# A change to a kernel

A Trainium2 kernel in Tile for eight cores. Each change is traced through the code before it is run; then its result is given, and at the end why.

## The inputs

From the reference program:

~~~python
D_MODEL = 1024
BATCH = 1
SEQ = 512
DEPTH = 2
HEAD_DIM = 64
SWA_HEADS = 6
SWA_KV_HEADS = 2
SWA_GROUP = SWA_HEADS // SWA_KV_HEADS
SWA_WINDOW = 128
DIL_WINDOWS = (128, 512, 2048)
DIL_RATES = (1, 4, 16)
DIL_GROUPS = 3
DIL_HEADS_PER_GROUP = 2
DIL_HEADS = DIL_GROUPS * DIL_HEADS_PER_GROUP
MEM_HEADS = 4
MEM_LEN = 256
N_BUCKETS = 32
MAX_DISTANCE = 2048
SELF_HEADS = SWA_HEADS + DIL_HEADS
FFN_DIM = 2816
BLOCK = 128
N_BRANCH = 3
N_SANDWICH = 6
EPS = 1e-6
A_Q = SWA_HEADS * HEAD_DIM
A_KV = SWA_KV_HEADS * HEAD_DIM
B_W = DIL_HEADS * HEAD_DIM
C_W = MEM_HEADS * HEAD_DIM
P_IN = A_Q + 2 * A_KV + 3 * B_W + C_W
kernel_name = "hybrid_swa_dilated_memory_macaron_block"
_drawn_inputs = setup_float32
def setup_float32(seed: int = 0) -> dict:
    key = jax.random.key(0)
    ks = jax.random.split(key, 20)
    f32 = jnp.float32
    def nrm(k, shape, fan_in):
        return jax.random.normal(k, shape, f32) * (fan_in ** -0.5)
    return {
        "x": jax.random.normal(ks[0], (BATCH, SEQ, D_MODEL), f32),
        "mem": jax.random.normal(ks[1], (BATCH, MEM_LEN, D_MODEL), f32),
        "rel_bias": 0.5 * jax.random.normal(ks[2], (N_BUCKETS, SELF_HEADS), f32),
        "norm_gain": 1.0 + 0.05 * jax.random.normal(ks[3], (DEPTH, N_SANDWICH, D_MODEL), f32),
        "mem_norm_gain": 1.0 + 0.05 * jax.random.normal(ks[4], (DEPTH, D_MODEL), f32),
        "w_ffn1_in": nrm(ks[5], (DEPTH, D_MODEL, 2 * FFN_DIM), D_MODEL),
        "w_ffn1_out": nrm(ks[6], (DEPTH, FFN_DIM, D_MODEL), FFN_DIM),
        "w_in": nrm(ks[7], (DEPTH, D_MODEL, P_IN), D_MODEL),
        "sinks": 0.5 * jax.random.normal(ks[8], (DEPTH, SWA_HEADS), f32),
        "w_mem_kv": nrm(ks[9], (DEPTH, D_MODEL, 2 * C_W), D_MODEL),
        "w_gate": nrm(ks[10], (DEPTH, D_MODEL, N_BRANCH * D_MODEL), D_MODEL),
        "b_gate": 0.01 * jax.random.normal(ks[11], (DEPTH, N_BRANCH, D_MODEL), f32),
        "w_br_a": nrm(ks[12], (DEPTH, A_Q, D_MODEL), A_Q),
        "w_br_b": nrm(ks[13], (DEPTH, B_W, D_MODEL), B_W),
        "w_br_c": nrm(ks[14], (DEPTH, C_W, D_MODEL), C_W),
        "w_o": nrm(ks[15], (DEPTH, D_MODEL, D_MODEL), D_MODEL),
        "w_ffn2_in": nrm(ks[16], (DEPTH, D_MODEL, 2 * FFN_DIM), D_MODEL),
        "w_ffn2_out": nrm(ks[17], (DEPTH, FFN_DIM, D_MODEL), FFN_DIM),
    }
def setup_float32(seed=0):
    import zlib
    import numpy as np
    out = dict(_drawn_inputs(seed))
    spreads = {}
    factors = {'sinks': 5.46, 'b_gate': 8.0}
    for name, (base, spread) in spreads.items():
        noise = np.random.default_rng([zlib.crc32(name.encode()), seed]).standard_normal(out[name].shape)
        drawn = base * np.exp(spread * noise) if base else spread * noise
        out[name] = __import__('jax').numpy.asarray(drawn.astype(out[name].dtype))
    for name, factor in factors.items():
        out[name] = (out[name] * factor).astype(out[name].dtype)
    return out
def setup_inputs():
    return {k: jnp.asarray(v).astype(jnp.bfloat16) for k, v in setup_float32(0).items()}
~~~

## The kernel

This version passes the check below. Parts that the changes do not touch are left out, as marked.

~~~python
import numpy as np
from contextlib import ExitStack
from concourse import mybir, bass
BF = mybir.dt.bfloat16
F32 = mybir.dt.float32
ALU = mybir.AluOpType
ACT = mybir.ActivationFunctionType
AX = mybir.AxisListType
EPS = 1e-6
NEG = -1e30
RG = [list(range(8))]
H = 352
MT = [(0, 128), (128, 128), (256, 96)]
DEPTH = 2
TOP, LEN = 511, 1024
def input_shard_spec():
    A = ("core_a", "core_b", "hbm")
    return {
        "w_ffn1_out": (None, A, None),
        "w_ffn2_out": (None, A, None),
        "w_gate": (None, None, A),
# ... lines 22 to 27 stand in the diff
    large = max_exact + (np.log(d / np.float32(max_exact)) / np.float32(np.log(2048 / max_exact))
                         * np.float32(16)).astype(np.int32)
    large = np.minimum(large, 31)
    return np.where(dist < max_exact, dist, large)
def _onehot(valid):
    oh = np.zeros((33, LEN), np.float32)
    for u in range(LEN):
# ... lines 35 to 40 left out
def _consts():
# ... lines 42 to 48 left out
    ], axis=1).astype(bf)
    idx = np.arange(128)
    ident = np.eye(128, dtype=np.float32)
    flip = np.zeros((128, 128), np.float32)
    flip[idx, (idx // 32) * 32 + 31 - idx % 32] = 1.0
# ... lines 54 to 56 left out
    return oh, np.concatenate([ident, flip, perm], axis=1).astype(bf), pair
def kernel(tc, ins, outs):
    nc = tc.nc
    out = outs[0]
    oh_np, id_np, pair_np = _consts()
    oh_d = nc.inline_tensor(oh_np, name="c_onehot")
    id_d = nc.inline_tensor(id_np, name="c_ident")
# ... lines 64 to 69 stand in the diff
        wp = es.enter_context(tc.sbuf_pool(name="wts", bufs=1))
        fw = es.enter_context(tc.sbuf_pool(name="ffnw", bufs=2))
        xp = es.enter_context(tc.sbuf_pool(name="xchg", bufs=1))
        wk = es.enter_context(tc.sbuf_pool(name="work", bufs=1))
        pp = es.enter_context(tc.psum_pool(name="mm", bufs=3))
        pt = es.enter_context(tc.psum_pool(name="tp", bufs=1))
        def mmt(h, shape=(128, 512), dt=F32):
            return pp.tile(list(shape), dt, name=f"mm{h}", tag=f"mm{h}")
        def tpt(h, shape, dt=BF):
            return pt.tile(list(shape), dt, name=f"tp{h}", tag=f"tp{h}")
        def wt(h, name, shape, dt, bufs=1):
            return wk.tile(list(shape), dt, name=f"{name}{h}", tag=f"{name}{h}", bufs=bufs)
        x, xbs = [], []
        for h in range(2):
            xb = wt(h, "xb", (128, 256), BF)
            src = ins["x"][0, bass.ds(pid * 32 + 256 * h, 32), :].rearrange("t (f c) -> (t f) c", f=4)
# ... lines 86 to 89 left out
        ident, flip, perm = idf[:, 0:128], idf[:, 128:256], idf[:, 256:384]
# ... lines 91 to 99 left out
        def pace(inst, n=1):
            for _ in range(n):
                if pending:
                    d = pending.pop(0)()
                    tc.add_manual_dep(d.ins, inst.ins.name, DEP, reason="pace weight loads")
        def queue_load(o, i):
            pending.append(lambda: nc.sync.dma_start(out=o, in_=i))
        def load_ffn(l, which):
            win, wout = ins[f"w_ffn{which}_in"], ins[f"w_ffn{which}_out"]
            wi = fw.tile([128, 8, 2, H], BF, name="wi", tag="wi")
            src = win[l].rearrange("(k p) (two n) -> p k two n", p=128, two=2)
            for k in range(8):
                queue_load(wi[:, k], src[:, k, :, bass.ds(pid * H, H)])
            wo = fw.tile([128, 3, 1024], BF, name="wo", tag="wo")
            for m, (o, n) in enumerate(MT):
# ... lines 115 to 130 stand in the diff
                queue_load(br[64 * hh:64 * hh + 64, 0:3, :],
                           ins["w_br_a"][l, 192 * hh:192 * hh + 192, :].rearrange("(i d) n -> d i n", d=64))
            b = ins["w_br_b"][l].rearrange("(k p) n -> p k n", p=128)
            for k in range(3):
                queue_load(br[:, 3 + k, :], b[:, k])
            b = ins["w_br_c"][l].rearrange("(k p) n -> p k n", p=128)
            for k in range(2):
                queue_load(br[:, 6 + k, :], b[:, k])
            o = wp.tile([128, 8, 1024], BF, name="w_o", tag="w_o")
            src = ins["w_o"][l].rearrange("(k p) n -> p k n", p=128)
            for k in range(8):
                queue_load(o[:, k], src[:, k])
            return br, o
        ffn_w = load_ffn(0, 1)
# ... lines 145 to 148 left out
        ones128 = cp.tile([128, 128], BF, name="ones128")
# ... lines 150 to 152 left out
        Qbs = []
# ... lines 154 to 164 left out
        nc.tensor.transpose(gps[:], grow[:], ident[0:104, 0:104])
        gT = cp.tile([128, 104], F32, name="gT")
        nc.vector.tensor_copy(gT[:], gps[:])
        def rstd_of(src, eps, h):
            junk = wt(h, "junk", (128, 256), BF)
            ss = wt(h, "ss", (128, 1), F32)
            nc.scalar.activation(junk[:], src, ACT.Square, accum_out=ss[:])
            p = tpt(h, (128, 1), F32)
            nc.tensor.matmul(p[:], lhsT=pairm[:], rhs=ss[:], start=True, stop=True)
            v = wt(h, "var", (128, 1), F32)
            nc.vector.tensor_scalar_add(v[:], p[:], eps)
# ... lines 176 to 183 stand in the diff
            for j in range(2):
                nc.tensor.transpose(tp[:, j, :], xn[:, 128 * j:128 * j + 128], ident)
            hT = wt(h, "hT", (128, 8, 32), BF)
            c0 = (l * 6 + i) * 8
            nc.vector.tensor_tensor(
                out=hT[:].rearrange("p (f j) t -> p j f t", f=4),
                in0=tp[:].rearrange("p j (f t) -> p j f t", f=4),
# ... lines 191 to 203 stand in the diff
                inc = 0
                for (dst, src, kind, pat) in pairs:
                    inc += cc.remote_dma_broadcast_einops(dst, src, remote_sem=s, sizes={"j": 8} if "(j p)" in pat else None, **{kind: pat})
                cc.wait_inc(s, inc, acquire=[p[0] for p in pairs])
        def gather_h(hT, h):
# ... lines 209 to 219 stand in the diff
                    last = nc.tensor.matmul(dst[0:n], lhsT=wi[:, k, two, o:o + n], rhs=hg[:, :, k, :],
                                            start=(k == 0), stop=(k == 7), skip_group_check=True)
                pace(last)
            def glu(pa, pb, n, m0, nm):
                t = wt(h, "glu", (128, 512), F32)
                w = 256 * nm
                nc.scalar.activation(t[0:n, 0:w], pa[0:n, 0:w], ACT.Tanh, scale=0.5)
                nc.vector.scalar_tensor_tensor(out=t[0:n, 0:w], in0=t[0:n, 0:w], scalar=1.0, in1=pa[0:n, 0:w],
                                               op0=ALU.add, op1=ALU.mult)
                nc.vector.tensor_tensor(out=hid[0:n, m0:m0 + nm, :].rearrange("p m t -> p (m t)"), in0=t[0:n, 0:w],
                                        in1=pb[0:n, 0:w], op=ALU.mult)
            pa, pb = mmt(h), mmt(h)
# ... lines 232 to 245 stand in the diff
                    o, n = MT[m]
                    for s in range(2):
                        c = 32 * (2 * s2 + s)
                        for f in range(4):
                            last = nc.tensor.matmul(po[32 * f:32 * f + 32, s, :], lhsT=hid[0:n, m, c:c + 32],
                                                    rhs=wo[0:n, m, 256 * f:256 * f + 256], start=(m == 0 and s == 0), stop=(m == 2),
                                                    tile_position=(0, 32 * f), skip_group_check=True)
                return last
            def done(po, s2):
                if s2 % 2:
                    nc.vector.tensor_copy(part[:, 2 * s2:2 * s2 + 2, :], po[:])
                else:
                    nc.scalar.copy(part[:, 2 * s2:2 * s2 + 2, :], po[:])
# ... lines 259 to 285 stand in the diff
                vs = wt(ty % 2, "glu", (6, LEN), BF)
                for c in range(0, LEN, 512):
                    pv = mmt(1)
                    nc.tensor.matmul(pv[0:n, :], lhsT=relb[:, h0:h1], rhs=scr[0:33, ty * LEN + c:ty * LEN + c + 512],
                                     start=True, stop=True)
                    nc.vector.tensor_copy(vs[0:n, c:c + 512], pv[0:n, :])
                nc.sync.dma_start(out=vec_d[h0:h1, :], in_=vs[0:n, :])
            for h in range(2):
                nk = 256 * (h + 1)
                b = cp.tile([128, 3, nk], BF, name=f"bias{h}")
                for i in range(3):
                    for part_, (h0, hs) in enumerate(((i, 3), (6 + 2 * i, 1))):
                        for a in range(2):
                            base = vec_d[h0 + hs * a, bass.ds(TOP - 31 - 256 * h - pid * 32, nk)]
# ... lines 300 to 316 stand in the diff
            for mt in range(2):
                mb = scr[:, 3072 + 1024 * mt:4096 + 1024 * mt]
                mn = scr[:, 5120 + 1024 * mt:6144 + 1024 * mt]
                nc.sync.dma_start(out=mb, in_=ins["mem"][0, 128 * mt:128 * mt + 128, :])
                ss = wt(mt, "mss", (128, 1), F32)
                nc.scalar.activation(mn, mb, ACT.Square, accum_out=ss[:])
                r = wt(mt, "mr", (128, 1), F32)
                nc.vector.tensor_scalar(out=r[:], in0=ss[:], scalar1=1.0 / 1024, scalar2=EPS, op0=ALU.mult, op1=ALU.add)
# ... lines 325 to 340 left out
            for l in range(2):
                vc = cp.tile([128, 2, 256], BF, name=f"vc{l}")
# ... lines 343 to 348 left out
        gB = cp.tile([128, 2, 3, 256], BF, name="gB")
# ... lines 350 to 352 left out
        def prep_small():
            ng = ins["norm_gain"]
            for l in range(2):
                for f in range(4):
                    v = ng[l, :, 256 * f:256 * f + 256].rearrange("(i two) c -> two i c", two=2)[1]
                    nc.scalar.dma_start(out=gB[32 * f:32 * f + 32, l, :, :], in_=v.partition_broadcast(32))
            for l in range(2):
                nc.sync.dma_start(out=brow[3 * l:3 * l + 3, :],
                                  in_=ins["b_gate"][l].rearrange("i (k p) -> (i k) p", p=128)[bass.ds(pid * 3, 3), :])
            snk = cp.tile([64, 6], BF, name="snk")
            for l in range(2):
                for hh in range(2):
                    nc.sync.dma_start(out=snk[32 * hh:32 * hh + 32, 3 * l:3 * l + 3],
                                      in_=ins["sinks"][l, 3 * hh:3 * hh + 3].partition_broadcast(32))
            nc.vector.tensor_scalar_mul(nsink[:], snk[:], -1.0)
# ... lines 368 to 411 stand in the diff
                gp = mmt(h, (128, 256))
# ... lines 413 to 446 stand in the diff
                        last = nc.tensor.matmul(od[64 * hh:64 * hh + 64, 32 * pr:32 * pr + 32], lhsT=v_of(t)[:, 64 * hh:64 * hh + 64],
                                                rhs=PT[:, t, c0 + 32 * hh:c0 + 32 * hh + 32], start=(t == 0), stop=(t == nt - 1),
                                                tile_position=(0, 64 * hh), skip_group_check=True)
                return last
            def dens(dcol, cols):
                for hh in range(2):
                    for n_, c in enumerate(cols[hh]):
                        last = nc.tensor.matmul(od[64 * hh:64 * hh + 64, 256 + 32 * dcol:288 + 32 * dcol], lhsT=ones[:], rhs=c,
# ... lines 455 to 485 stand in the diff
            nc.vector.tensor_reduce(mj[64:128, :], negm[64:128, 0:3], axis=AX.X, op=ALU.min)
# ... lines 487 to 492 stand in the diff
            nc.scalar.activation(ek[0:64, :], ek[0:64, :], ACT.Exp)
            Ds = wt(h, "Ds", (128, 3, 64), BF)
            for i in range(3):
# ... lines 496 to 529 stand in the diff
            acc = wt(h, "glu", (128, 2, 256), F32)
            for b, (k0, k1) in enumerate(((0, 3), (3, 6), (6, 8))):
                bp = mmt(h, (128, 256))
                for t in range(8):
# ... lines 534 to 610 stand in the diff
            exchange([(xg[:], xo[:], "repeat", "R p c -> S p R c")], h)
            o = out[0, 256 * h:256 * h + 256, :].rearrange("(r t) c -> t r c", r=8)
# ... lines 613 to 615 stand in the diff
~~~

## The check

Each version is built for the chip and then run in the instruction-level simulator with its race detector on. The run must end, and the outputs must be finite and agree with the reference within bounds. A version can fail by a data race, a semaphore race, a deadlock, NaN or inf, wrong values, a read of memory that it has not written, or a refusal by the build. The simulator fills memory that was never written with NaN and refuses most reads of bytes that still belong to an earlier tile. Tile gives a tile its slot at its first write; tiles of one tag take their slots in the order in which the code first writes them, while other ready work may be reordered; a deadlock over slots is found when the kernel is built.

## Change 1, to the kernel above

~~~diff
--- before.py
+++ after.py
@@ -22,6 +22,11 @@
         "w_mem_kv": ("core_a", None, ("core_b", "hbm")),
         "mem_norm_gain": ("core_a", None),
     }
+def _take(g, n):
+    for _ in range(n):
+        if next(g, 1) is not None:
+            return
+        yield
 def _bucket(dist):
     max_exact = 16
     d = np.maximum(dist, 1).astype(np.float32)
@@ -64,6 +69,13 @@
     pr_d = nc.inline_tensor(pair_np, name="c_pair")
     vec_d = nc.dram_tensor("bias_vecs", [12, LEN], BF)
     pid = nc.sync.partition_id()
+    g3, g6 = (pid >= 3), (pid >= 6)
+    o_q1 = 128 * pid - 64 * ((pid >= 1) + (pid >= 2)) + 384 * g3 + 768 * g6
+    o_q2 = o_q1 + 192 - 128 * g3
+    o_kv = 128 * pid + 384 + 512 * (pid >= 1) - 896 * (pid >= 4) + 768 * (pid >= 5)
+    o_q1 = o_q1.with_bounds(min_val=0, max_val=1920)
+    o_q2 = o_q2.with_bounds(min_val=64, max_val=1984)
+    o_kv = o_kv.with_bounds(min_val=384, max_val=1664)
     DEP = mybir.DependencyInfo(mybir.DependencyClass.Sync, mybir.DependencyReason.DATA)
     with ExitStack() as es:
         cp = es.enter_context(tc.sbuf_pool(name="const", bufs=1))
@@ -115,16 +127,19 @@
                 queue_load(wo[0:n, m, :], wout[l, o:o + n, :])
             return wi, wo
         def load_in(l):
-            t = wp.tile([128, 8, 2048], BF, name="w_in", tag="w_in")
             src = ins["w_in"][l].rearrange("(k p) n -> p k n", p=128)
-            for k in range(8):
-                queue_load(t[:, k, 0:1024], src[:, k, 0:1024])
-                queue_load(t[:, k, 1024:2048], src[:, k, 1024:2048])
+            tq = wp.tile([128, 8, 2, 64], BF, name="w_q", tag="w_q", bufs=2)
+            tk = wp.tile([128, 8, 128], BF, name="w_kv", tag="w_kv", bufs=2)
+            for k in range(0, 8, 4):
+                queue_load(tk[:, k:k + 4], src[:, k:k + 4, bass.ds(o_kv, 128)])
+            for k in range(0, 8, 4):
+                for a, o in enumerate((o_q1, o_q2)):
+                    queue_load(tq[:, k:k + 4, a], src[:, k:k + 4, bass.ds(o, 64)])
             g = wp.tile([128, 8, 384], BF, name="w_g", tag="w_g", bufs=2)
             src = ins["w_gate"][l].rearrange("(k p) n -> p k n", p=128)
             for k in range(0, 8, 2):
                 queue_load(g[:, k:k + 2], src[:, k:k + 2])
-            return t, g
+            return tk, tq, g
         def load_out(l):
             br = wp.tile([128, 8, 1024], BF, name="w_br", tag="w_br")
             for hh in range(2):
@@ -176,8 +191,7 @@
             r = wt(h, "rstd", (128, 1), F32)
             nc.gpsimd.tensor_tensor(out=r[:], in0=v[:], in1=mhalf[:], op=ALU.pow)
             return r
-        def prenorm_T(l, i, h):
-            r = rstd_of(x[h][:], EPS, h)
+        def pre_T(r, l, i, h):
             xn = wt(h, "xn", (128, 256), BF)
             nc.vector.tensor_scalar_mul(xn[:], x[h][:], r[:])
             tp = tpt(h, (128, 2, 128))
@@ -191,13 +205,6 @@
                 in1=gT[:, c0:c0 + 8].rearrange("p (f j) -> p j f", f=4).unsqueeze(3).to_broadcast([128, 2, 4, 32]),
                 op=ALU.mult)
             return hT
-        def postnorm_add(y, l, ii, half, yscale, h):
-            r = rstd_of(y, EPS * yscale * yscale, h)
-            t = wt(h, "pn", (128, 256), F32)
-            nc.vector.scalar_tensor_tensor(out=t[:], in0=y, scalar=r[:], in1=gB[:, l, ii, :],
-                                           op0=ALU.mult, op1=ALU.mult)
-            nc.vector.scalar_tensor_tensor(out=x[h][:], in0=t[:], scalar=0.5 if half else 1.0, in1=x[h][:],
-                                           op0=ALU.mult, op1=ALU.add)
         def exchange(pairs, stream):
             with tc.collective(replica_groups=RG, shared_outs=[p[0] for p in pairs], sems=1, stream=stream) as cc:
                 (s,) = cc.sems
@@ -209,11 +216,10 @@
             hg = xp.tile([128, 8, 8, 32], BF, name=f"hg{h}", tag=f"hg{h}")
             exchange([(hg[:], hT[:], "repeat", "R p k t -> S p R k t")], h)
             return hg
-        def ffn_pre(l, which, h):
-            return gather_h(prenorm_T(l, 0 if which == 1 else 4, h), h)
-        def ffn_in(hg, wts, h):
+        def ffn_in(hg, wts, h, res):
             wi, wo = wts
             hid = wt(h, "hid", (128, 3, 256), BF)
+            res["hid"] = hid
             def proj(dst, two, m):
                 o, n = MT[m]
                 for k in range(8):
@@ -232,14 +238,18 @@
             for two, p in ((0, pa), (1, pb)):
                 for m in range(2):
                     proj(p[:, 256 * m:256 * m + 256], two, m)
-            glu(pa, pb, 128, 0, 2)
+                    if (two, m) == (1, 1):
+                        glu(pa, pb, 128, 0, 2)
+                    yield
             pa2, pb2 = mmt(h, (128, 256)), mmt(h, (128, 256))
             proj(pa2, 0, 2)
+            yield
             proj(pb2, 1, 2)
             glu(pa2, pb2, 96, 2, 1)
-            return hid
-        def ffn_out(hid, wts, h):
+            yield
+        def ffn_out(res, wts, h):
             wi, wo = wts
+            hid = res["hid"]
             part = xp.tile([128, 8, 256], BF, name=f"part{h}", tag=f"part{h}")
             def mms(po, s2, ms):
                 for m in ms:
@@ -259,27 +269,49 @@
             pos = [mmt(h, (128, 2, 256)) for _ in range(2)]
             for s2 in range(2):
                 mms(pos[s2], s2, (0, 1))
+                yield
             for s2 in range(2):
                 pace(mms(pos[s2], s2, (2,)))
                 done(pos[s2], s2)
+            yield
             for s2 in (2, 3):
                 po = mmt(h, (128, 2, 256))
                 pace(mms(po, s2, (0, 1, 2)))
                 done(po, s2)
+                if s2 == 2:
+                    yield
             recv = xp.tile([128, 8, 256], BF, name=f"recv{h}", tag=f"recv{h}")
             exchange([(recv[:], part[:], "rearrange", "R p S c -> S p R c")], h)
-            return recv
-        def ffn_post(recv, l, which, h):
+            res["recv"] = recv
+            yield
+        def norms(y, l, ii, half, yscale, nxt, h, res):
+            r = rstd_of(y, EPS * yscale * yscale, h)
+            yield
+            t = wt(h, "pn", (128, 256), F32)
+            nc.vector.scalar_tensor_tensor(out=t[:], in0=y, scalar=r[:], in1=gB[:, l, ii, :],
+                                           op0=ALU.mult, op1=ALU.mult)
+            nc.vector.scalar_tensor_tensor(out=x[h][:], in0=t[:], scalar=0.5 if half else 1.0, in1=x[h][:],
+                                           op0=ALU.mult, op1=ALU.add)
+            if nxt is None:
+                return
+            ln, i = nxt
+            r = rstd_of(x[h][:], EPS, h)
+            yield
+            res["hg"] = gather_h(pre_T(r, ln, i, h), h)
+            yield
+        def ffn_post(res, l, which, h, nxt):
+            recv = res["recv"]
             y = mmt(h, (128, 256))
             for r in range(8):
                 nc.tensor.matmul(y[:], lhsT=ident, rhs=recv[:, r, :], start=(r == 0), stop=(r == 7))
-            postnorm_add(y[:], l, 0 if which == 1 else 2, True, 2.0, h)
+            yield
+            yield from norms(y[:], l, 0 if which == 1 else 2, True, 2.0, nxt, h, res)
         bias = []
         def prep_bias():
             relb = cp.tile([33, 12], BF, name="relb")
             nc.vector.memset(relb[32:33, :], NEG)
             nc.sync.dma_start(out=relb[0:32, :], in_=ins["rel_bias"][:, :])
-            scr = wp.tile([128, 8192], BF, name="scr", tag="w_br")
+            scr = wp.tile([33, 4 * LEN], BF, name="scr")
             nc.sync.dma_start(out=scr[0:33, 0:4 * LEN], in_=oh_d[:, :])
             for ty, (h0, h1) in enumerate(((0, 6), (6, 8), (8, 10), (10, 12))):
                 n = h1 - h0
@@ -300,17 +332,11 @@
                             src = bass.AP(base.tensor, base.offset, [[1, 32], [1, nk]])
                             o0 = 64 * part_ + 32 * a
                             nc.sync.dma_start(out=b[o0:o0 + 32, i, :], in_=src)
-                bp = cp.tile([128, 3, nk], BF, name=f"biasp{h}")
-                for i in range(3):
-                    for a in range(h + 1):
-                        nc.gpsimd.tensor_copy(
-                            out=bp[:, i, 256 * a:256 * a + 256].rearrange("p (b r t) -> p b r t", b=2, r=8),
-                            in_=b[:, i, 256 * a:256 * a + 256].rearrange("p (r b t) -> p b r t", r=8, b=2))
-                bias.append((b, bp))
+                bias.append(b)
         memkv = cp.tile([128, 8, 256], BF, name="memkv")
         vcs = []
         def prep_mem():
-            scr = wp.tile([128, 8192], BF, name="scr2", tag="w_o")
+            scr = wp.tile([128, 7168], BF, name="scr2")
             memT = scr[:, 0:2048].rearrange("p (k m) -> p k m", k=8)
             mkv = scr[:, 2048:3072].rearrange("p (k n) -> p k n", k=8)
             nc.sync.dma_start(out=mkv, in_=ins["w_mem_kv"][0].rearrange("(k p) n -> p k n", p=128))
@@ -368,44 +394,30 @@
             bps = tpt(1, (128, 6))
             nc.tensor.transpose(bps[:], brow[:], ident[0:6, 0:6])
             nc.vector.tensor_scalar_mul(bT[:], bps[:], 0.5)
-        st = [dict(), dict()]
-        def mix_pre(l, h):
-            st[h]["hT"] = prenorm_T(l, 2, h)
-            st[h]["hg"] = gather_h(st[h]["hT"], h)
-        def mix_kv(l, h, w_in, n_pace):
-            s = st[h]
-            hT = s["hT"]
-            kvp = mmt(h, (128, 256))
-            for t, c in enumerate((384, 1024, 1152, 1280)):
-                for k in range(8):
-                    last = nc.tensor.matmul(kvp[:, 32 * t:32 * t + 32], lhsT=w_in[:, k, c:c + 128], rhs=hT[:, k, :],
-                                            start=(k == 0), stop=(k == 7), skip_group_check=True)
+        KV = xp.tile([128, 2, 8, 256], BF, name="KV")
+        Vt = xp.tile([128, 2, 2, 4, 128], BF, name="Vt")
+        def mix_kvq(s, h, w_kv, w_q):
+            hg = s["hg"]
+            kvp, qp = mmt(h, (128, 256)), mmt(h, (128, 256))
             for k in range(8):
-                for v, c in enumerate((512, 1408, 1536, 1664)):
-                    last = nc.tensor.matmul(kvp[32 * v:32 * v + 32, 128:256], lhsT=hT[:, k, :], rhs=w_in[:, k, c:c + 128],
-                                            start=(k == 0), stop=(k == 7), tile_position=(0, 32 * v), skip_group_check=True)
-            pace(last, n_pace)
+                last = nc.tensor.matmul(kvp[:], lhsT=w_kv[:, k, :], rhs=hg[:, :, k, :], start=(k == 0), stop=(k == 7))
+            pace(last)
             ks = wt(h, "ks", (128, 256), BF)
-            nc.vector.tensor_copy(ks[:], kvp[:])
-            exchange([(s["K"], ks[:, 0:128], "repeat", "R p c -> S p R c"),
-                      (s["V"], ks[:, 128:256], "repeat", "R (j p) c -> S (R p) j c")], h)
-            qp = mmt(h, (128, 8, 32))
-            for i in range(3):
-                for k in range(8):
-                    for hh in range(2):
-                        c = 192 * hh + 64 * i
-                        nc.tensor.matmul(qp[64 * hh:64 * hh + 64, i, :], lhsT=w_in[:, k, c:c + 64], rhs=hT[:, k, :],
-                                         start=(k == 0), stop=(k == 7), tile_position=(0, 64 * hh), skip_group_check=True)
-            for t, c in enumerate((640, 768, 896, 1792, 1920)):
-                for k in range(8):
-                    last = nc.tensor.matmul(qp[:, 3 + t, :], lhsT=w_in[:, k, c:c + 128], rhs=hT[:, k, :],
-                                            start=(k == 0), stop=(k == 7), skip_group_check=True)
-                if t % 2:
-                    pace(last, n_pace)
+            nc.scalar.copy(ks[:], kvp[:])
+            yield
+            for k in range(8):
+                last = nc.tensor.matmul(qp[:], lhsT=w_q[:, k].rearrange("p a c -> p (a c)"), rhs=hg[:, :, k, :],
+                                        start=(k == 0), stop=(k == 7))
+            pace(last)
+            qs = wt(h, "qs", (128, 8, 32), BF)
+            nc.vector.tensor_scalar_mul(qs[:].rearrange("p s t -> p (s t)"), qp[:], 0.125)
+            qr = xp.tile([128, 8, 32], BF, name=f"qr{h}", tag=f"qr{h}")
+            exchange([(KV[:, h], ks[:], "repeat", "R p c -> S p R c"),
+                      (qr[:], qs[:], "rearrange", "R p S t -> S p R t")], h)
             for hh in range(2):
-                nc.scalar.mul(out=Qbs[h][64 * hh:64 * hh + 64, :, hh, :], in_=qp[64 * hh:64 * hh + 64], mul=0.125)
-        def mix_gates(l, h, w_g, n_pace):
-            s = st[h]
+                nc.vector.tensor_copy(Qbs[h][64 * hh:64 * hh + 64, :, hh, :], qr[64 * hh:64 * hh + 64])
+            yield
+        def mix_gates(s, l, h, w_g):
             hg = s["hg"]
             gs = wt(h, "gs", (128, 8, 3, 32), BF)
             for j in range(3):
@@ -413,34 +425,34 @@
                 for k in range(8):
                     last = nc.tensor.matmul(gp[:], lhsT=w_g[:, k, 128 * j:128 * j + 128], rhs=hg[:, :, k, :],
                                             start=(k == 0), stop=(k == 7))
-                pace(last, n_pace)
+                pace(last)
                 t = wt(h, "glu", (128, 256), F32)
                 nc.scalar.activation(t[:], gp[:], ACT.Tanh, scale=0.5, bias=bT[:, 3 * l + j:3 * l + j + 1])
                 nc.vector.tensor_scalar(out=gs[:, :, j, :], in0=t[:].rearrange("p (r t) -> p r t", r=8), scalar1=0.5, scalar2=0.5,
                                         op0=ALU.mult, op1=ALU.add)
+                if j < 2:
+                    yield
             gr = xp.tile([128, 8, 96], BF, name=f"gr{h}", tag=f"gr{h}")
             exchange([(gr[:], gs[:].rearrange("p s j t -> p s (j t)"), "rearrange", "R p S c -> S p R c")], h)
             s["gr"] = gr
-        def attention(l, h, n_pace):
-            s = st[h]
+            yield
+        def attention(s, l, h):
             Qb = Qbs[h]
             nh = h + 1
             nk = 256 * nh
             q64 = [Qb[:, pr].rearrange("p a t -> p (a t)") for pr in range(8)]
-            Kg, Vg, Kp = st[0]["Kall"], st[0]["Vall"], st[0]["Kp"]
-            for kt in range(4):
-                nc.vector.tensor_copy(out=Kp[:, h, kt].rearrange("p b (r t) -> p b r t", r=8),
-                                      in_=Kg[:, h, :, kt, :].rearrange("p r (b t) -> p b r t", b=2))
             vc = vcs[l]
             negm = wt(h, "negm", (128, 4), BF)
-            sm = mmt(h, (128, 256))
-            for p_ in range(2):
-                nc.tensor.matmul(sm[64 * p_:64 * p_ + 64, :], lhsT=q64[6 + p_], rhs=memkv[:, 4 * l + p_, :],
-                                 start=True, stop=True, tile_position=(0, 64 * p_), skip_group_check=True)
-            nc.vector.tensor_reduce(negm[:, 3:4], sm[:], axis=AX.X, op=ALU.max, negate=True)
             D = wt(h, "D", (128, 4, 128), BF)
-            nc.vector.tensor_scalar_mul(D[:, 3, :], ident, negm[:, 3:4])
-            od = mmt(h)
+            PAIRS = [((i, 0), (3 + i, 1 + i)) for i in range(3)]
+            def scores(i):
+                sp = mmt(h, (128, nk))
+                nc.tensor.matmul(sp[:], lhsT=flip, rhs=bias[h][:, i, :], start=True, stop=False, skip_group_check=True)
+                for p_, (qi, kt) in enumerate(PAIRS[i]):
+                    last = nc.tensor.matmul(sp[64 * p_:64 * p_ + 64, :], lhsT=q64[qi], rhs=KV[:, 0:nh, kt, :],
+                                            start=False, stop=True, tile_position=(0, 64 * p_), skip_group_check=True)
+                nc.vector.tensor_reduce(negm[:, i:i + 1], sp[:], axis=AX.X, op=ALU.max, negate=True)
+                return last
             def pv(pr, v_of, PT, c0, nt):
                 for hh in range(2):
                     for t in range(nt):
@@ -455,31 +467,13 @@
                                                 start=(n_ == 0), stop=(n_ == len(cols[hh]) - 1),
                                                 tile_position=(0, 64 * hh), skip_group_check=True)
                 return last
-            stm = mmt(h, (128, 2, 128))
-            for t in range(2):
-                nc.tensor.matmul(stm[:, t, :], lhsT=ones128[:], rhs=D[:, 3, :], start=True, stop=False, skip_group_check=True)
-                for p_ in range(2):
-                    nc.tensor.matmul(stm[:, t, 64 * p_:64 * p_ + 64], lhsT=memkv[:, 4 * l + p_, 128 * t:128 * t + 128],
-                                     rhs=q64[6 + p_], start=False, stop=True, skip_group_check=True)
-            PTm = wt(h, "PTm", (128, 2, 128), BF)
-            nc.scalar.activation(PTm[:], stm[:], ACT.Exp)
+            for i in range(3):
+                pace(scores(i))
+                yield
+            sm = mmt(h, (128, 256))
             for p_ in range(2):
-                pv(6 + p_, lambda t: vc[:, t, 128 * p_:128 * p_ + 128], PTm, 64 * p_, 2)
-                dens(4 + p_, [[PTm[:, t, 64 * p_ + 32 * hh:64 * p_ + 32 * hh + 32] for t in range(2)] for hh in range(2)])
-            rd = wt(h, "rd", (128, 6, 32), F32)
-            oT = wt(h, "oT", (128, 8, 32), BF)
-            o3 = od[:, 0:256].rearrange("p (a t) -> p a t", a=8)
-            d3 = od[:, 256:448].rearrange("p (a t) -> p a t", a=6)
-            def rcp(a0, a1):
-                nc.vector.reciprocal(rd[:, a0:a1], d3[:, a0:a1])
-            for i in range(3):
-                sp = mmt(h, (128, nk))
-                nc.tensor.matmul(sp[:], lhsT=flip, rhs=bias[h][0][:, i, :], start=True, stop=False, skip_group_check=True)
-                for p_, (qi, kt) in enumerate(((i, 0), (3 + i, 1 + i))):
-                    nc.tensor.matmul(sp[64 * p_:64 * p_ + 64, :], lhsT=q64[qi],
-                                     rhs=Kg[:, 0:nh, :, kt, :].rearrange("p h r t -> p (h r) t"),
-                                     start=False, stop=True, tile_position=(0, 64 * p_), skip_group_check=True)
-                nc.vector.tensor_reduce(negm[:, i:i + 1], sp[:], axis=AX.X, op=ALU.max, negate=True)
+                nc.tensor.matmul(sm[64 * p_:64 * p_ + 64, :], lhsT=q64[6 + p_], rhs=memkv[:, 4 * l + p_, :],
+                                 start=True, stop=True, tile_position=(0, 64 * p_), skip_group_check=True)
             nm = wt(h, "nm", (128, 3), BF)
             nc.vector.tensor_tensor(out=nm[0:64, :], in0=negm[0:64, 0:3], in1=nsink[:, 3 * l:3 * l + 3], op=ALU.min)
             mj = wt(h, "mj", (128, 1), BF)
@@ -487,6 +481,14 @@
             nc.vector.tensor_copy(nm[64:128, :], mj[64:128, :].to_broadcast([64, 3]))
             for i in range(3):
                 nc.vector.tensor_scalar_mul(D[:, i, :], ident, nm[:, i:i + 1])
+            nc.vector.tensor_reduce(negm[:, 3:4], sm[:], axis=AX.X, op=ALU.max, negate=True)
+            nc.vector.tensor_scalar_mul(D[:, 3, :], ident, negm[:, 3:4])
+            vps = tpt(h, (128, 8, 128))
+            for t2 in range(2):
+                for v in range(4):
+                    nc.tensor.transpose(vps[:, 4 * t2 + v, :], KV[:, h, 4 + v, 128 * t2:128 * t2 + 128], ident)
+            nc.scalar.copy(Vt[:, h].rearrange("p a v c -> p (a v c)"), vps[:].rearrange("p v c -> p (v c)"))
+            yield
             ek = wt(h, "ek", (128, 3), F32)
             nc.gpsimd.memset(ek[64:128, :], 0.0)
             nc.vector.tensor_tensor(out=ek[0:64, :], in0=nm[0:64, :], in1=nsink[:, 3 * l:3 * l + 3], op=ALU.subtract)
@@ -496,34 +498,66 @@
                 nc.vector.tensor_scalar_mul(Ds[:, i, :], ident[:, 0:64], ek[:, i:i + 1])
             nt = 2 * nh
             PTs = []
-            for i in range(3):
+            def transposed(i):
                 sT = mmt(h, (128, nt, 128))
-                bv = bias[h][1][:, i, :].rearrange("p (t k) -> p t k", k=128)
                 for t in range(nt):
-                    hk, t2 = t // 2, t % 2
-                    nc.tensor.matmul(sT[:, t, :], lhsT=bv[:, t, :], rhs=flip, start=True, stop=False, skip_group_check=True)
-                    nc.tensor.matmul(sT[:, t, :], lhsT=ones128[:], rhs=D[:, i, :], start=False, stop=False, skip_group_check=True)
-                    for p_, (qi, kt) in enumerate(((i, 0), (3 + i, 1 + i))):
-                        last = nc.tensor.matmul(sT[:, t, 64 * p_:64 * p_ + 64], lhsT=Kp[:, hk, kt, t2, :],
-                                                rhs=q64[qi], start=False, stop=True, skip_group_check=True)
-                pace(last, n_pace)
+                    nc.tensor.matmul(sT[:, t, :], lhsT=bias[h][:, i, 128 * t:128 * t + 128], rhs=flip, start=True, stop=False,
+                                     skip_group_check=True)
+                    for p_, (qi, kt) in enumerate(PAIRS[i]):
+                        nc.tensor.matmul(sT[:, t, 64 * p_:64 * p_ + 64], lhsT=KV[:, t // 2, kt, 128 * (t % 2):128 * (t % 2) + 128],
+                                         rhs=q64[qi], start=False, stop=False, skip_group_check=True)
+                    last = nc.tensor.matmul(sT[:, t, :], lhsT=ones128[:], rhs=D[:, i, :], start=False, stop=True, skip_group_check=True)
+                pace(last)
                 PT = wt(h, "PT", (128, 4, 128), BF, bufs=3)
                 nc.scalar.activation(PT[:, 0:nt, :], sT[:], ACT.Exp)
                 PTs.append(PT)
-                pv(i, lambda t: Vg[:, t // 2, t % 2, :], PT, 0, nt)
-                pv(3 + i, lambda t: Vg[:, t // 2, 2 * (1 + i) + t % 2, :], PT, 64, nt)
+            def weighted(i):
+                PT = PTs[i]
+                pv(i, lambda t: Vt[:, t // 2, t % 2, 0, :], PT, 0, nt)
+                pv(3 + i, lambda t: Vt[:, t // 2, t % 2, 1 + i, :], PT, 64, nt)
                 last = dens(i, [[Ds[:, i, 32 * hh:32 * hh + 32]] + [PT[:, t, 32 * hh:32 * hh + 32] for t in range(nt)] for hh in range(2)])
-                pace(last, n_pace)
+                pace(last)
+            def rcp(a0, a1):
+                nc.vector.reciprocal(rd[:, a0:a1], d3[:, a0:a1])
+            rd = wt(h, "rd", (128, 6, 32), F32)
+            oT = wt(h, "oT", (128, 8, 32), BF)
+            transposed(0)
+            yield
+            transposed(1)
+            yield
+            od = mmt(h)
+            o3 = od[:, 0:256].rearrange("p (a t) -> p a t", a=8)
+            d3 = od[:, 256:448].rearrange("p (a t) -> p a t", a=6)
+            weighted(0)
+            yield
+            transposed(2)
+            yield
+            weighted(1)
+            yield
+            stm = mmt(h, (128, 2, 128))
+            for t in range(2):
+                nc.tensor.matmul(stm[:, t, :], lhsT=ones128[:], rhs=D[:, 3, :], start=True, stop=False, skip_group_check=True)
+                for p_ in range(2):
+                    nc.tensor.matmul(stm[:, t, 64 * p_:64 * p_ + 64], lhsT=memkv[:, 4 * l + p_, 128 * t:128 * t + 128],
+                                     rhs=q64[6 + p_], start=False, stop=True, skip_group_check=True)
+            PTm = wt(h, "PTm", (128, 2, 128), BF)
+            nc.scalar.activation(PTm[:], stm[:], ACT.Exp)
+            yield
+            weighted(2)
+            dens(3, [[P_[:, t, 64 + 32 * hh:96 + 32 * hh] for P_ in PTs for t in range(nt)] for hh in range(2)])
+            yield
+            for p_ in range(2):
+                pv(6 + p_, lambda t: vc[:, t, 128 * p_:128 * p_ + 128], PTm, 64 * p_, 2)
+                dens(4 + p_, [[PTm[:, t, 64 * p_ + 32 * hh:64 * p_ + 32 * hh + 32] for t in range(2)] for hh in range(2)])
+            rcp(0, 3)
+            rcp(3, 4)
             rcp(4, 6)
-            rcp(0, 3)
-            dens(3, [[P_[:, t, 64 + 32 * hh:96 + 32 * hh] for P_ in PTs for t in range(nt)] for hh in range(2)])
-            rcp(3, 4)
-            nc.vector.tensor_tensor(out=oT[:, 6:8], in0=o3[:, 6:8], in1=rd[:, 4:6], op=ALU.mult)
             nc.vector.tensor_tensor(out=oT[:, 0:3], in0=o3[:, 0:3], in1=rd[:, 0:3], op=ALU.mult)
             nc.vector.tensor_tensor(out=oT[:, 3:6], in0=o3[:, 3:6], in1=rd[:, 3:4].to_broadcast([128, 3, 32]), op=ALU.mult)
+            nc.vector.tensor_tensor(out=oT[:, 6:8], in0=o3[:, 6:8], in1=rd[:, 4:6], op=ALU.mult)
             s["oT"] = oT
-        def mix_merge(l, h, wts, n_pace):
-            s = st[h]
+            yield
+        def mix_merge(s, l, h, wts):
             br, wo = wts
             oT, gr = s["oT"], s["gr"]
             g = gr[:].rearrange("p r c -> p (r c)")
@@ -534,77 +568,39 @@
                     for k in range(k0, k1):
                         last = nc.tensor.matmul(bp[:, 32 * t:32 * t + 32], lhsT=br[:, k, 128 * t:128 * t + 128], rhs=oT[:, k, :],
                                                 start=(k == k0), stop=(k == k1 - 1), skip_group_check=True)
-                pace(last, n_pace)
+                pace(last)
                 nc.vector.tensor_tensor(out=acc[:, min(b, 1), :], in0=g[:, 256 * b:256 * b + 256], in1=bp[:], op=ALU.mult)
                 if b == 1:
                     nc.vector.tensor_tensor(out=acc[:, 0, :], in0=acc[:, 0, :], in1=acc[:, 1, :], op=ALU.add)
+                if b < 2:
+                    yield
             mg = wt(h, "mg", (128, 256), BF)
             nc.vector.tensor_tensor(out=mg[:], in0=acc[:, 0, :], in1=acc[:, 1, :], op=ALU.add)
+            yield
             y = mmt(h, (128, 256))
             for k in range(8):
                 for f in range(4):
                     last = nc.tensor.matmul(y[32 * f:32 * f + 32, :], lhsT=mg[:, 32 * k:32 * k + 32], rhs=wo[:, k, 256 * f:256 * f + 256],
                                             start=(k == 0), stop=(k == 7), tile_position=(0, 32 * f), skip_group_check=True)
-            pace(last, n_pace)
-            postnorm_add(y[:], l, 1, False, 1.0, h)
-        Kall = xp.tile([128, 2, 8, 4, 32], BF, name="Kall")
-        Vall = xp.tile([128, 2, 8, 128], BF, name="Vall")
-        for h in range(2):
-            st[h]["K"] = Kall[:, h].rearrange("p r k t -> p r (k t)")
-            st[h]["V"] = Vall[:, h]
-        Kp = xp.tile([128, 2, 4, 2, 128], BF, name="Kp")
-        st[0]["Kall"], st[0]["Vall"], st[0]["Kp"] = Kall, Vall, Kp
+            pace(last)
+            yield
+            yield from norms(y[:], l, 1, False, 1.0, (l, 4), h, s)
+        def step(g, n=1):
+            for _ in range(n):
+                if next(g, 1) is not None:
+                    return
+        def drain(*gs):
+            for g in gs:
+                for _ in g:
+                    pass
+        def weave(pattern, **gs):
+            for c in pattern:
+                next(gs[c], None)
+            drain(*gs.values())
         def flush(left=0):
             while len(pending) > left:
                 pending.pop(0)()
-        hgA = ffn_pre(0, 1, 0)
-        hgB = ffn_pre(0, 1, 1)
-        for l in range(DEPTH):
-            if l == 0:
-                w_in, w_g = load_in(0)
-            hidA = ffn_in(hgA, ffn_w, 0)
-            recvA = ffn_out(hidA, ffn_w, 0)
-            if l == 0:
-                prep_small()
-                prep_mem()
-                prep_bias()
-            hidB = ffn_in(hgB, ffn_w, 1)
-            ffn_post(recvA, l, 1, 0)
-            mix_pre(l, 0)
-            recvB = ffn_out(hidB, ffn_w, 1)
-            if l == 0:
-                flush()
-            w_out = load_out(l)
-            ffn_w2 = load_ffn(l, 2)
-            mix_kv(l, 0, w_in, 2)
-            mix_gates(l, 0, w_g, 1)
-            ffn_post(recvB, l, 1, 1)
-            mix_pre(l, 1)
-            mix_kv(l, 1, w_in, 2)
-            flush(11)
-            attention(l, 0, 1)
-            mix_merge(l, 0, w_out, 1)
-            hgA = ffn_pre(l, 2, 0)
-            mix_gates(l, 1, w_g, 1)
-            attention(l, 1, 1)
-            mix_merge(l, 1, w_out, 1)
-            flush()
-            hgB = ffn_pre(l, 2, 1)
-            if l + 1 < DEPTH:
-                nxt = load_ffn(l + 1, 1)
-                w_in, w_g = load_in(l + 1)
-            hidA = ffn_in(hgA, ffn_w2, 0)
-            recvA = ffn_out(hidA, ffn_w2, 0)
-            hidB = ffn_in(hgB, ffn_w2, 1)
-            ffn_post(recvA, l, 2, 0)
-            if l + 1 < DEPTH:
-                hgA = ffn_pre(l + 1, 1, 0)
-            recvB = ffn_out(hidB, ffn_w2, 1)
-            ffn_post(recvB, l, 2, 1)
-            if l + 1 < DEPTH:
-                ffn_w = nxt
-                hgB = ffn_pre(l + 1, 1, 1)
-        for h in range(2):
+        def store(h):
             xo = wt(h, "xn", (128, 256), BF)
             nc.vector.tensor_copy(xo[:], x[h][:])
             xg = xp.tile([128, 8, 256], BF, name=f"recv{h}", tag=f"recv{h}")
@@ -613,3 +609,63 @@
             for f in range(4):
                 eng = nc.scalar if f % 2 else nc.sync
                 eng.dma_start(out=o[:, :, 256 * f:256 * f + 256], in_=xg[32 * f:32 * f + 32])
+        A, B = dict(), dict()
+        st = (A, B)
+        es.enter_context(tc.manual_schedule(engines={mybir.EngineType.PE}))
+        for h in range(2):
+            r = rstd_of(x[h][:], EPS, h)
+            st[h]["hg"] = gather_h(pre_T(r, 0, 0, h), h)
+        w_kv, w_q, w_g = load_in(0)
+        w_out = load_out(0)
+        postB = iter(())
+        for l in range(DEPTH):
+            weave("aabababbaa", a=ffn_in(A["hg"], ffn_w, 0, A), b=postB)
+            drain(ffn_out(A, ffn_w, 0))
+            fB = ffn_in(B["hg"], ffn_w, 1, B)
+            step(fB, 5)
+            pA = ffn_post(A, l, 1, 0, (l, 2))
+            step(pA); step(fB); step(pA)
+            oB = ffn_out(B, ffn_w, 1)
+            step(oB, 3); step(pA); drain(oB); drain(pA)
+            if l == 0:
+                prep_small()
+                prep_bias()
+                prep_mem()
+            flush()
+            ffn_w2 = load_ffn(l, 2)
+            pB = ffn_post(B, l, 1, 1, (l, 2))
+            weave("kkpgpgpgp", k=mix_kvq(A, 0, w_kv, w_q), p=pB, g=mix_gates(A, l, 0, w_g))
+            aA = attention(A, l, 0)
+            kB = mix_kvq(B, 1, w_kv, w_q)
+            weave("aaaaaaakak", a=aA, k=kB)
+            gB_ = mix_gates(B, l, 1, w_g)
+            mA = mix_merge(A, l, 0, w_out)
+            weave("gmgmgmm", g=gB_, m=_take(mA, 4))
+            aB = attention(B, l, 1)
+            weave("aaamaaamaaam", a=_take(aB, 9), m=mA)
+            flush()
+            if l + 1 < DEPTH:
+                nxt = load_ffn(l + 1, 1)
+                w_kv, w_q, w_g = load_in(l + 1)
+            fA = ffn_in(A["hg"], ffn_w2, 0, A)
+            step(fA)
+            drain(aB)
+            mB = mix_merge(B, l, 1, w_out)
+            weave("fmfmmfmfmfm", f=fA, m=_take(mB, 6))
+            oA = ffn_out(A, ffn_w2, 0)
+            weave("oom", o=oA, m=mB)
+            if l + 1 < DEPTH:
+                w_out = load_out(l + 1)
+            fB = ffn_in(B["hg"], ffn_w2, 1, B)
+            last_l = l + 1 == DEPTH
+            pA = ffn_post(A, l, 2, 0, None if last_l else (l + 1, 0))
+            step(fB, 5); step(pA); step(fB); step(pA)
+            oB = ffn_out(B, ffn_w2, 1)
+            step(oB, 3); step(pA); drain(oB); drain(pA)
+            postB = ffn_post(B, l, 2, 1, None if last_l else (l + 1, 0))
+            if last_l:
+                store(0)
+                drain(postB)
+                store(1)
+            else:
+                ffn_w = nxt
~~~

### Trace

1. Hunks in order.
   - `_take` is new.
   - Column offsets `o_q1`, `o_q2`, `o_kv` come from `pid`.
   - `load_in`: `w_in` becomes `w_q` and `w_kv` (bufs=2).
   - `prenorm_T` becomes `pre_T`, and `postnorm_add` and `ffn_pre` go.
   - `ffn_in`, `ffn_out`, `ffn_post` become generators, with a new `norms` reading `gB`.
   - `scr` and `scr2` leave the tags `w_br` and `w_o`, and `biasp` goes.
   - K/V/Q are now projected per core from `hg` and exchanged into `KV` and `qr`; `Vt` is new.
   - `attention` is reordered (tags `mm`, `tp`, `PT`, `D`), and `mix_merge` yields.
   - The driver is rewritten with `weave`, `step`, `drain`, and a manual schedule on PE. The calls to `prep_small`, `prep_bias` and `prep_mem` move.

2. Do the offsets name the right columns?
   - `o_q1`: pid 0 gives 0, pid 2 gives 256-128 = 128, pid 3 gives 384-128+384 = 640, pid 7 gives 896-128+384+768 = 1920.
   - `o_q2` adds 192 below pid 3 and 64 from there on, ending at 1984.
   - `o_kv`: pid 0 gives 384, pid 1 gives 1024, pid 3 gives 1280, pid 4 gives 512+384+512-896 = 512, pid 5 gives 1408, pid 7 gives 1664.
   - These are the old lists (384, 1024, 1152, 1280), (512, 1408, 1536, 1664) and the old query columns. 1984+64 = 2048 stays within `w_in`. Closed by arithmetic.

3. Space, in bytes per partition.
   - Removed: `w_in` 32768, `biasp` 1536+3072, `Kall`+`Vall`+`Kp` 12288.
   - Added: `w_q` 4096, `w_kv` 4096, `scr` 8192, `scr2` 14336, `KV` 8192, `Vt` 4096, plus `qs` and `qr` 512 each for two streams, 2048 in all.
   - The total falls by 4608. The last slice of `scr2` is `6144+1024` to 7168, its exact width.
   - PSUM: `mm0` and `mm1` at three banks, `tp0` and `tp1` at one, eight in all. `vps` is 8*128*2 = 2048 bytes, one bank as the Trainium skill's PSUM page sizes it. No overflow.

4. Can the PE program order hang on slots?
   - Attention on stream 0 holds `od` from after `transposed(1)`. `sT` and later `stm` add at most two more `mm0` tiles, within three.
   - `ffn_in` opens `pa`, `pb`, `pa2`, `pb2`. The fourth waits for `pa`, which the first `glu` frees from ScalarE and VectorE earlier in code order.
   - `weave("gmgmgmm", ...)` mixes gates of stream 1 (`glu1`) with merge of stream 0 (`glu0`). `acc` is not displaced.
   - `PT` has three slots and three tiles. No cycle appears.

5. Do the generators hand their results on in time?
   - `mix_merge` yields seven times: two branch yields, `mg`, `y`, then three in `norms`.
   - `_take(mA, 4)` stops after `y`, and the next weave drains `mA`, so `A["hg"]` exists when `fA` is made.
   - `_take(mB, 6)` leaves the gather to `weave("oom", ...)`, which drains it before `B["hg"]` is read.
   - `mB` reads `s["oT"]` at its first `next`, after `drain(aB)`. Closed.

6. Are the weights loaded before use?
   - After layer 0's attention the queue takes 11 (`load_ffn`) and 10 (`load_in`) items. `fA` paces 6, `oA` 4 and `mB` 4, so 14 leave before `fB`. The 11 FFN loads are out before the next layer, and `flush()` precedes `mix_kvq`.
   - The first `load_ffn(0, 1)` depends on lines left out, so nothing is claimed about it.

7. The accumulation order in `transposed` and `scores`: `start=True` on the bias matmul covers all columns of the slice, later ones use `start=False`. In `transposed`, slice `t` finishes before slice `t+1` starts; clearing bits of the bank leaves the data of finished slices, as the Trainium skill's PSUM page states. In `scores` the flip matmul writes 128 partitions before both halves add. Sound.

8. Who writes `gB`, and when?
   - Its printed writer is in `prep_small`: `nc.scalar.dma_start(out=gB[32 * f:32 * f + 32, l, :, :], ...)`.
   - Its reader is `norms`: `in1=gB[:, l, ii, :]`.
   - In the old driver `prep_small()` ran after `recvA` and before `ffn_post(recvA, l, 1, 0)`, so the write came first.
   - New driver, l = 0: `pA = ffn_post(A, l, 1, 0, (l, 2))`. The first `step(pA)` runs the eight `y` matmuls and yields.
   - The second `step(pA)` enters `norms`, computes `r` and yields.
   - The third, in `step(oB, 3); step(pA)`, executes the `scalar_tensor_tensor` with `in1=gB[:, 0, 0, :]`.
   - `drain(pA)` then finishes the gather. Only afterwards stands `if l == 0: prep_small()`.

9. Could something else fill `gB` earlier?
   - The `gB = cp.tile(...)` line is followed by three lines left out, then `def prep_small()`. `brow`, `bT` and `nsink` are used inside `prep_small` and `bT`, `nsink` elsewhere, and three lines fit their creation; that is not needed for the finding, since `prep_small` remains the only printed writer.
   - Could Tile move the DMA ahead of the read? Dependencies follow the traced order: the read is recorded first, so the later write becomes a write after read and must wait. At the read the tile has had no first write and so has no slot or content.
   - All 256 columns of `gB[:, 0, 0, :]` on all 128 partitions are unwritten. The suspicion stands, on every core.

10. Other moved readers: `bT` and `nsink` are read in `mix_gates` and `attention`, after `prep_small`. `bias`, `memkv` and `vcs` are read after `prep_bias` and `prep_mem`. Only `gB` is read too early.

11. Weighing. The offsets, space, slots, hand-over and accumulation hold on the printed lines. The first stream's post-norm in layer 0 reads `gB` before any instruction has written it, on every schedule. The forecast is a refusal of a read of memory never written. Were the read let through, NaN would enter `x[0]`, which is the lesser form of the same fault.

Verdict before the run: it reads memory that it has not written, or goes out of bounds (chance of passing: 4 in 100).

### Result

The version read memory that it had not written, or went out of bounds.

~~~text
concourse.bass_interp.WorkerFailure: Worker process crashed during simulation: 2 (exit code 1), 3 (exit code 1), 4 (exit code 1), 5 (exit code 1), 6 (exit code 1), 7 (exit code 1), 8 (exit code 1)
Worker 2 raised RuntimeError: Attempt to read data for sbuf tensor gB_167 (id: 23) accessed memory that's uninitialized
(The other workers' errors are in this exception's `raised`, and on stderr.)
~~~

## Trying a fix

Step 8 found it: the message's sbuf tensor gB_167 is the gB that norms reads in the third step(pA) of layer 0, before prep_small() is traced. The printed line names worker 2; 2 to 8 crashed. The repair moves that call alone to just after drain(ffn_out(A, ffn_w, 0)).

~~~diff
--- before.py
+++ after.py
@@ -622,4 +622,6 @@
             weave("aabababbaa", a=ffn_in(A["hg"], ffn_w, 0, A), b=postB)
             drain(ffn_out(A, ffn_w, 0))
+            if l == 0:
+                prep_small()
             fB = ffn_in(B["hg"], ffn_w, 1, B)
             step(fB, 5)
@@ -629,5 +631,4 @@
             step(oB, 3); step(pA); drain(oB); drain(pA)
             if l == 0:
-                prep_small()
                 prep_bias()
                 prep_mem()
~~~

The gB loads are now traced before pA exists, so each read in norms waits for them. No space is added. The transpose into bps takes the one tp1 slot after stream 1's first gather has released it and before its next user, so the fixed PE order closes no cycle. The main risk is a second fault, in the rewritten attention or exchanges, that the crash hid. Chance of passing: 77 in 100.

The patched version passed the check.

The run confirms that the traced order was the fault and bears out the forecast; the patched version was not run on a chip. The patch cures it. Moving all of `prep_small` orders more than `gB` needs: the `bps` transpose, which waits for the `brow` loads, now precedes stream 1's `ffn_in` in the manual PE order. Only the `gB` loads had to move.

## Why change 1 failed

Dependencies follow the traced order: a read traced before its only printed writer gets no dependency on it, and the later DMA must wait for the read. The old driver was protected because `prep_small()` stood before `ffn_post(recvA, l, 1, 0)`.

A chip would be harmed too (not run): whatever bytes lie in `gB` would scale `y` into `x[0]`.

The trace in hindsight. The trace's forecast was right and for the true cause. Step 8 decided it, by counting the three trips of `pA` against the place of `prep_small()`.

Step 6 is false at "so 14 leave before `fB`": `_take(aB, 9)` leaves three of attention's twelve stages, so `drain(aB)` runs `weighted(2)` after the loads are queued and paces one more, 15 in all. Its finding on the 11 FFN loads stands.

Step 9 says the tile "has no slot or content". The message reports an access to the tensor's memory, so the version built and `gB` had storage, without written content. That step also guessed at left-out lines, but did not need them.

The result settles that the fault appears in simulation and not at the build. Seven of the eight workers are listed, which fits "on every core" without proving it. The patched version's pass agrees with step 10, that no other moved reader comes too early.

To carry over. When a driver is turned into interleaved generators and one-time preparation calls move, list each tile those calls fill and count the steps to its first reader in traced order.
